# A change to a kernel

A Trainium2 kernel in raw Bass. Each change is traced through the code before it is run; then its result is given, and at the end why.

## The inputs

From the reference program:

~~~python
D_MODEL = 1024
BATCH = 1
SEQ = 1024
DEPTH = 1
DEC_BATCH = 8
DEC_SEQ = 8
PAST_LEN = 8192
PAGE_SIZE = 128
N_META = 16
H_A = 4
DK_A = 128
DV_A = 128
D_QK_A = H_A * DK_A
D_A = H_A * DV_A
D_QKV_A = 2 * D_QK_A + D_A
CONV_A = 4
H_B = 8
P_B = 64
D_B = H_B * P_B
G_B = 2
N_B = 128
D_XBC = D_B + 2 * G_B * N_B
CONV_B = 4
D_C = 512
CONV_C = 3
D_MIX = D_A + D_B + D_C
CHUNK = 64
PROJ_SPLITS = (D_QKV_A, D_A, H_A, H_A, D_XBC, D_B, H_B, D_C, D_C, D_C)
D_PROJ = D_QKV_A + D_A + 2 * H_A + D_XBC + D_B + H_B + 3 * D_C
N_EGROUPS = 4
EXP_PER_GROUP = 4
N_EXPERTS = N_EGROUPS * EXP_PER_GROUP
TOP_K = 2
D_FF_E = 256
EPS = 1e-6
kernel_name = "hymba_gdn_ssd_shortconv_hmoe_step"
~~~

The reference program's inputs, by name, type and shape:

~~~text
x_prompt: float32 [1, 1024, 1024]
x_sample: float32 [8, 8, 1024]
state_gdn: float32 [1, 8, 4, 128, 128]
state_gdn_conv: float32 [1, 8, 3, 1536]
state_ssd: float32 [1, 8, 8, 64, 128]
state_ssd_conv: float32 [1, 8, 3, 1024]
state_sconv: float32 [1, 8, 2, 512]
meta_tokens: float32 [16, 1024]
norm1_w: float32 [1, 1024]
w_in: float32 [1, 1024, 5136]
conv_a_w: float32 [1, 4, 1536]
a_log_a: float32 [1, 4]
dt_bias_a: float32 [1, 4]
onorm_a_w: float32 [1, 128]
conv_b_w: float32 [1, 4, 1024]
conv_b_b: float32 [1, 1024]
a_log_b: float32 [1, 8]
dt_bias_b: float32 [1, 8]
d_skip_b: float32 [1, 8]
onorm_b_w: float32 [1, 512]
conv_c_w: float32 [1, 3, 512]
w_out: float32 [1, 1536, 1024]
norm2_w: float32 [1, 1024]
w_router_g: float32 [1, 1024, 4]
w_router_e: float32 [1, 1024, 16]
w_gate: float32 [1, 16, 1024, 256]
w_up: float32 [1, 16, 1024, 256]
w_down: float32 [1, 16, 256, 1024]
final_norm_w: float32 [1024]
~~~

## The kernel

This version passes the check below. Parts that the changes do not touch are left out, as marked.

~~~python
from contextlib import ExitStack
import numpy as np
import concourse.bass as bass
from concourse import mybir
F32 = mybir.dt.float32
F32R = mybir.dt.float32r
ALU = mybir.AluOpType
ACT = mybir.ActivationFunctionType
AX = mybir.AxisListType
P = 128
D = 1024
KD = D // P
N_META, SEQ = 16, 1024
TP = N_META + SEQ
NSEQ, LSEQ = 8, 8
TS = NSEQ * LSEQ
T = TP + TS
NT, TW = 3, T // 3
HA, DK = 4, 128
HB, PB, GB, NB = 8, 64, 2, 128
CH = 104
# ... lines 22 to 30 left out
NE, NG, EPG, FF, TOPK = 16, 4, 4, 256, 2
NMIX = 12
# ... lines 33 to 35 left out
ROW_G = 32
# ... lines 37 to 46 left out
    def sb(self, name, shape, dt=F32):
        return self.stack.enter_context(self.nc.sbuf_tensor(name, shape, dt))
# ... lines 49 to 64 left out
        self.io, self.hn, self.g_dram = io, hn, g_dram
# ... lines 66 to 94 left out
        gr, rows_a, step = self.gr, self.rows_a, self.act_step
# ... lines 96 to 205 left out
        sums = ps[:, 0, :, 0:TW]
# ... lines 207 to 557 left out
    def __init__(self, m, name, names, before=()):
        self.sem, self.names, self.n, self.before = m.sem(name), names, len(names), list(before)
# ... lines 560 to 564 left out
def bc(col, n):
    return col.unsqueeze(2).to_broadcast([col.shape[0], col.shape[1], n])
R_G, R_SSD, R_Q, R_K, R_B, NROWS = 0, 4, 12, 16, 20, 24
class Columns:
# ... lines 569 to 572 left out
    def of(self, c, n=CH):
        a, b = self.a[0:n, c], self.b[0:n, c]
        return dict(ssd=a[:, 1, HA:NR], sub=a[:, 2, 0:HA], add=a[:, 3, 0:HA], dt=b[:, 1, HA:NR],
                    kd=self.er[0:n, c, 0:HA], xd=self.xd[0:n, c], root=self.root[0:n, c])
# ... lines 577 to 585 left out
def recurrence_phase(nc, io, qkv, x, bcs, rows, columns, ahead, g_dram, masks, xbc_dram):
    L, HP, HPG = CH, HA // 2, HB // GB
    queries, keys, values = qkv
    rows_a, rows_b, rows_c = rows
    with ExitStack() as stack:
# ... lines 591 to 594 left out
        decayed = m.sem("rc_decayed")
# ... lines 596 to 600 left out
        def sb(name, shape):
            return m.sb("rc_" + name, shape)
        heads = [L, HA, L]
        CB = 4
# ... lines 605 to 607 left out
        gb, eb = sb("gb", [L, NROWS - R_SSD, L]), sb("eb", [P, R_B, L])
        dec_t, dec = sb("dect", [L, R_B - R_SSD, L]), sb("dec", [L, 2 * HA, L])
        kd, vb, rhs, drhs = (sb(n, [L, HA, DK]) for n in ("kd", "vb", "rhs", "drhs"))
        M16, mt, lm = sb("m16", heads), sb("mt", heads), sb("lm", heads)
        m2, m2t, m4, m4t, m8 = (sb(n, heads) for n in ("m2", "m2t", "m4", "m4t", "m8"))
        r0, r1, r2, r3 = (sb(n, heads) for n in ("r0", "r1", "r2", "r3"))
        y, yt, y2, y2t, y4 = m2, m2t, m4, m4t, m8
        vv, z1, z2 = r0, r1, r2
        qkt, qg, kg = sb("qkt", heads), sb("qg", [P, HA, L]), sb("kg", [P, HA, L])
        w, S, S1 = sb("w", [L, HA, DK]), sb("s", [P, HA, DK]), sb("s1", [P, HA, DK])
        bt, xdt, xdd = sb("bt", [L, GB, NB]), sb("xdt", [L, HB, PB]), sb("xdd", [L, HB, PB])
        cbt, egs, yst = sb("cbt", [L, HB, L]), sb("egs", [P, 4, L]), sb("yst", [P, 4, L])
        SS, SS1, skip = sb("ss", [P, HB, PB]), sb("ss1", [P, HB, PB]), sb("skip", [P, 4])
        ps = m.ps("rc_ps", [P, 8, 512])
        bank = [ps[:, i, :] for i in range(8)]
        X, Y, Z = (5, 0), (6, 1), (7, 2)
        K, V, KK, QK = bank[1], bank[2], bank[3], bank[4]
        def sq_(b, n=HP):
            return b[0:L, 0:n * L].rearrange("p (h t) -> p h t", h=n)
        def wide(b, n=HP):
            return b[0:L, 0:n * DK].rearrange("p (h t) -> p h t", h=n)
        def tall(b):
            return b[:, 0:HP * L].rearrange("p (h t) -> p h t", h=HP)
        kk_ps = sq_(KK, HA)
        xt_ps = KK[0:L, :].rearrange("p (h t) -> p h t", t=PB)
        cb_ps = QK[0:L, 0:GB * L].rearrange("p (g t) -> p g t", g=GB)
# ... lines 634 to 636 left out
        full, ident, neg_t, neg = masks[:, 0, :], masks[0:L, 0, 0:L], masks[0:L, 1, 0:L], masks[0:L, 2, 0:L]
# ... lines 638 to 647 left out
        def waiter(eng):
            def wait(steps, c, name):
                if c >= 0:
                    eng.wait_ge(steps.sem, steps.at(c, name))
            return wait
        block = stack.enter_context(nc.Block())
        @block.sync
        def _(sp):
# ... lines 656 to 664 left out
            def load_eb(c):
# ... lines 666 to 668 left out
                cut = slice(c * CH, (c + 1) * CH)
# ... lines 670 to 675 left out
            sp.dma_start(skip[:], io["d_skip"]).then_inc(const_loaded, 16)
            load_gs(0)
            sp.wait_ge(rows_done, 5)
            sp.dma_start(g_dram[R_K:R_B], rows_a[96:96 + HA, :]).then_inc(rows_sent, 16)
            sp.dma_start(g_dram[R_B:], rows_a[64:64 + HA, :]).then_inc(rows_sent, 16)
            sp.dma_start(g_dram[R_Q:R_K], rows_b[96:96 + HA, :]).then_inc(rows_sent, 16)
# ... lines 682 to 684 left out
            for c in range(1, NCH):
# ... lines 686 to 688 left out
                if c == 3:
                    sp.dma_start(ahead.gb[:], g_dram[:, TP:T].partition_broadcast(P)).then_inc(ahead.gb_loaded, 16)
            wait(v, NCH - 1, "s1")
            sp.dma_start(io["new_gdn_p"], S[:]).then_inc(moved, 16)
            sp.dma_start(io["new_ssd_p"], SS[:]).then_inc(moved, 16)
            sp.wait_ge(moved, 32)
        @block.gpsimd
        def _(pool):
            wait = waiter(pool)
            def gdn_tables(c):
                col = columns.of(c)
                wait(v, c - 1, "lm")
                wait(v, c - 1, "qkt")
                pool.wait_ge(gg_loaded, 16 * (c + 1))
                pool.tensor_tensor(dec_q, gb_q, bc(col["sub"], L), ALU.subtract).then_inc(q.sem, 1)
                pool.tensor_tensor(dec_k, gb_k, bc(col["sub"], L), ALU.subtract).then_inc(q.sem, 1)
# ... lines 705 to 708 left out
                pool.tensor_tensor(dec_16, bc(col["add"], L), gb_b, ALU.subtract).then_inc(q.sem, 1)
# ... lines 710 to 712 left out
            def ssd_tables(c):
                wait(v, c - 1, "cbt")
                pool.wait_ge(gs_loaded, 16 * (c + 1))
                pool.tensor_tensor(dec_s, gb_s, bc(columns.of(c)["ssd"], L), ALU.subtract).then_inc(q.sem, 1)
                wait(q, c, "s")
                pool.tensor_tensor(dec_s, dec_s, over(neg_t, HB), ALU.add).then_inc(q.sem, 1)
            pool.wait_ge(dve_set, 12)
            pool.wait_ge(cols_done, 1)
            def decay(c):
                wait(a, c, "eb_g")
                wait(v, c - 1, "s1")
                wait(v, c - 1, "ss")
                pool.tensor_tensor(S1[:], S[:], eb[:, R_G:R_SSD, L - 1:L].to_broadcast([P, HA, DK]), ALU.mult
                                   ).then_inc(decayed, 1)
                pool.tensor_tensor(SS1[:], SS[:], eb[:, R_SSD:R_Q, L - 1:L].to_broadcast([P, HB, PB]), ALU.mult
                                   ).then_inc(decayed, 1)
# ... lines 729 to 737 left out
        def _(act):
            wait = waiter(act)
            def copy(dst, src):
                act.copy(dst, src).then_inc(a.sem, 1)
# ... lines 742 to 744 left out
            def exp(dst):
                act.activation(dst, dst, ACT.Exp).then_inc(a.sem, 1)
# ... lines 747 to 759 left out
            def scaled(dst, src, col):
                for h in range(HA):
                    ins = act.activation(dst[:, h, :], src[:, h, :], ACT.Copy, scale=col[:, h:h + 1])
                ins.then_inc(a.sem, 1)
            act.wait_ge(dve_set, 12)
            for c in range(NCH + 1):
                n = CH if c < NCH else TS
                act.wait_ge(turned, c + 1)
                at = bank[c % CB][0:n, :].rearrange("p (r c) -> p r c", c=32)
                act.copy(columns.a[0:n, c], at[:, 0:4, 0:NR])
                act.copy(columns.b[0:n, c], at[:, 5:10:4, 0:NR]).then_inc(cols_done, 1)
# ... lines 771 to 778 left out
            for c in range(NCH):
                col = columns.of(c)
# ... lines 781 to 816 left out
        def _(dve):
            wait = waiter(dve)
            def tt_(dst, x, z, op):
                dve.tensor_tensor(dst, x, z, op).then_inc(v.sem, 1)
# ... lines 821 to 827 left out
            dve.memset(eps[:], DK * EPS).then_inc(dve_set, 1)
            dve.memset(S[:], 0.0).then_inc(dve_set, 1)
            dve.memset(SS[:], 0.0).then_inc(dve_set, 1)
# ... lines 831 to 849 left out
            for c in range(NCH):
                col = columns.of(c)
# ... lines 852 to 854 left out
                def take(name, dst, bank_of, g, view=sq_):
                    wait(p, c, f"{name}{g}")
                    dve.tensor_copy(dst[:, pair(g), :], view(bank[bank_of[g]])).then_inc(v.sem, 1)
# ... lines 858 to 861 left out
                wait(p, c, "kk")
# ... lines 863 to 870 left out
                wait(p, c, "qk")
# ... lines 872 to 877 left out
                wait(p, c, "xt")
# ... lines 879 to 886 left out
                for g in range(GB):
                    hs = slice(g * HPG, (g + 1) * HPG)
                    ins = dve.tensor_tensor(cbt[:, hs, :], cb_ps[:, g:g + 1, :].to_broadcast([L, HPG, L]),
                                            dec_s[:, hs, :], ALU.mult)
                ins.then_inc(v.sem, 1)
                wait(p, c, "ks")
                wait(a, c, "vb")
# ... lines 894 to 898 left out
                wait(p, c, "sy_state")
                wait(a, c, "egs")
                tt_(yst[:], ys_ps, egs[:], ALU.mult)
                wait(p, c, "sy")
                for n in range(4):
                    xn = x[:, n:n + 1, c * CH:(c + 1) * CH]
                    ins = dve.scalar_tensor_tensor(xn, xn, skip[:, n:n + 1], sy_ps[:, n:n + 1, :], ALU.mult, ALU.add)
                ins.then_inc(v.sem, 1)
                wait(v, c, "sy")
# ... lines 908 to 910 left out
                wait(p, c, "sds")
                dve.wait_ge(decayed, 2 * c + 2)
# ... lines 913 to 917 left out
                for g in range(2):
                    wait(p, c, f"ds{g}")
# ... lines 920 to 922 left out
        def _(pe):
            wait = waiter(pe)
# ... lines 925 to 928 left out
            def turn(dst, src, n):
                for h in range(n):
                    mm = pe.transpose(dst[:, h, :], src[:, h, :], full)
                mm.then_inc(p.sem, 1)
            def prod(b, lhs, rhs_, g, view=sq_):
                products(view(bank[b]), lhs, rhs_, range(g * HP, (g + 1) * HP)).then_inc(p.sem, 1)
# ... lines 935 to 947 left out
            for c in range(NCH):
# ... lines 949 to 955 left out
                products(sq_(QK, HA), kc, qc, all_heads).then_inc(p.sem, 1)
                for g, (b, bt_) in enumerate(((Y[0], Z[0]), (X[1], X[0]))):
                    wait(v, c, f"mt{g}")
# ... lines 959 to 973 left out
                wait(v, c, "qkt")
                for g in range(GB):
                    pe.transpose(bt_ps[:, g, :], bcc[:, g, :], full)
                for g in range(GB):
                    mm = pe.matmul(cb_ps[:, g, :], bcc[:, g, :], bcc[:, GB + g, :], start=True, stop=True)
                mm.then_inc(p.sem, 1)
                for g in range(2):
                    wait(a, c, f"m4_{g}")
                    wait(v, c, f"r1_{g}")
                    prod(Y[g], m4t, m4, g)
                    prod(Z[g], m4, r1, g)
                wait(v, c, "kg")
                wait(a, c, "m8_1")
                products(wide(K, HA), kg, S, all_heads).then_inc(p.sem, 1)
                for g in range(2):
                    wait(v, c, f"r2_{g}")
                    prod(X[g], m8, r2, g)
                for g in range(2):
                    wait(v, c, f"r3_{g}")
                    prod(Z[g], r3, lm, g)
                    prod(X[g], lm, r3, g)
                for n in range(4):
                    mm = pe.matmul(ys_ps[:, n, :], SS[:, 2 * n:2 * n + 2, :].rearrange("p h t -> p (h t)"),
                                   bcc[:, GB + n // 2, :], start=True, stop=True)
                mm.then_inc(p.sem, 1)
                wait(v, c, "cbt")
                for h in range(HB):
                    half = slice((h % 2) * PB, (h % 2 + 1) * PB)
                    mm = pe.matmul(sy_ps[half, h // 2, :], xdt[:, h, :], cbt[:, h, :], start=True, stop=True)
                mm.then_inc(p.sem, 1)
                W = HPG * PB
                wait(a, c, "bt")
                for g in range(GB):
                    mm = pe.matmul(QK[:, g * W:(g + 1) * W], bt[:, g, :],
                                   xdd[:, g * HPG:(g + 1) * HPG, :].rearrange("p h t -> p (h t)"), start=True, stop=True)
                mm.then_inc(p.sem, 1)
                for g in range(2):
                    wait(a, c, f"y{g}")
                    wait(v, c, f"yt{g}")
                    wait(v, c, ("sy_state", "rhs")[g])
                    prod(Y[g], yt, y, g)
                    prod(Z[g], y, yt, g)
                wait(v, c, "sy")
                products(wide(KK, HA), r3, rhs, all_heads).then_inc(p.sem, 1)
                for g in range(2):
                    wait(a, c, f"y2t{g}")
                    wait(v, c, f"vv{g}")
                    prod(Y[g], y2t, y2, g)
                    prod(X[g], y2, vv, g)
                for g in range(2):
                    wait(a, c, f"y4_{g}")
                    wait(v, c, f"z1_{g}")
                    prod(Z[g], y4, z1, g)
                o = [tall(bank[X[g]]) for g in range(2)]
                wait(v, c, "qg")
                for h in range(HA):
                    pe.matmul(o[h // HP][:, h % HP, :], S[:, h, :], qg[:, h, :], start=(h % HP == 0), stop=False)
                wait(a, c, "rhs")
                for g in range(2):
                    wait(v, c, f"z2_{g}")
                    prod(Y[g], z2, drhs, g, wide)
                turn(wide(V, HA), tokens(values, min(c + 1, NCH - 1)), HA)
                for g in range(2):
                    wait(v, c, f"w{g}")
                    for h in range(g * HP, (g + 1) * HP):
                        mm = pe.matmul(o[g][:, h % HP, :], w[:, h, :], qkt[:, h, :], start=False, stop=(h % HP == HP - 1))
                    mm.then_inc(p.sem, 1)
                    if g == 0:
# ... lines 1042 to 1060 stand in the diff
        m = Memory(nc, stack)
        p, v, a = Steps(m, "ds_pe", SAM_PE), Steps(m, "ds_dve", SAM_DVE), Steps(m, "ds_act", SAM_ACT)
        q = Steps(m, "ds_pool", SAM_POOL)
        gb, gb_loaded = ahead.gb, ahead.gb_loaded
        state_moved, sstate_moved = m.sem("ds_state"), m.sem("ds_sstate")
        skip_loaded, neg_set = m.sem("ds_skipl"), m.sem("ds_neg")
# ... lines 1067 to 1086 stand in the diff
            return bank[i][0:L, 0:HA * L].rearrange("p (h t) -> p h t", h=HA)
        def wide(i):
            return bank[i][0:L, :].rearrange("p (h t) -> p h t", h=HA)
        def tall(i):
# ... lines 1091 to 1103 stand in the diff
        @block.sync
        def _(sp):
# ... lines 1106 to 1127 stand in the diff
            def copy(dst, src):
                act.copy(dst, src).then_inc(a.sem, 1)
            def exp(dst, src):
                act.activation(dst, src, ACT.Exp).then_inc(a.sem, 1)
            wait(v, "neg_b")
            exp(dec[:], dec[:])
            act.wait_ge(gb_loaded, 16)
# ... lines 1135 to 1162 stand in the diff
            tt_(dec[:], dec[:], over(neg, HA), ALU.add)
            tt_(dec_k, gb[0:L, R_K:R_B], bc(col["sub"], L), ALU.subtract)
# ... lines 1165 to 1177 stand in the diff
            wait(a, "dec_t")
            dve.scalar_tensor_tensor(mt[:], sq_(3), -1.0, dec_k, ALU.mult, ALU.mult).then_inc(v.sem, 1)
            wait(v, "mt")
            tt_(r0[:], mt[:], over(ident, HA), ALU.add)
            wait(p, "v")
# ... lines 1183 to 1192 stand in the diff
            wait(p, "cb")
            for g in range(GB):
                hs = slice(g * HPG, (g + 1) * HPG)
# ... lines 1196 to 1263 stand in the diff
            def each(dst, lhs, rhs_):
                for h in range(HA):
                    mm = pe.matmul(dst[:, h, :], lhs(h), rhs_(h), start=True, stop=True)
                mm.then_inc(p.sem, 1)
            def prod(dst, lhs, rhs_):
# ... lines 1269 to 1353 stand in the diff
SPARES = 4
NTILE = -(-T // P)
NL = NG + NE
MIX_ORDER = ((0, 0), (1, 0), (0, 1))
U32, I32 = mybir.dt.uint32, mybir.dt.int32
def in_turn(i):
    return (i % NG) * EPG + i // NG
def tile_rows(t):
    return min(P, T - t * P)
def mix_phase(nc, io, q, x, z_dram, yc_dram, masks, ones, lg, h2_dram, x2_dram):
    LAND = 3
    with ExitStack() as stack:
        m = Memory(nc, stack)
        w_r = [m.sb(f"o_w{i}", [P, KD, NMIX, P], F32R) for i in ("hi", "lo")]
        mixed = [m.sb(f"o_mix{i}", [P, 2, NMIX, P], F32R) for i in ("hi", "lo")]
        land = m.sb("o_land", [P, LAND, NMIX * P])
        mix, z, xt = m.sb("o_mix", [P, NMIX, P]), m.sb("o_z", [P, 8, P]), m.sb("o_xt", [P, KD, P])
        sq, h2t, w2r = m.sb("o_sq", [P, 8, P]), m.sb("o_h2t", [P, KD, P]), m.sb("o_w2r", [P, D])
        wr, ow, yw = m.sb("o_wr", [P, KD, NL]), m.sb("o_ow", [P, 1]), m.sb("o_yw", [P, 4])
        eps, rs = m.sb("o_eps", [P, 1]), m.sb("o_rs", [P, NTILE, 1])
        rows_of = land[:].rearrange("p a c -> p (a c)")
        x2, h2 = rows_of[:, 0:D], [rows_of[:, (1 + b) * D:(2 + b) * D] for b in range(2)]
        ps_x = m.ps("o_psx", [P, 2, 2, 512])
        ps_a, ps_b, ps_h = m.ps("o_psa", [P, 512]), m.ps("o_psb", [P, 512]), m.ps("o_psh", [P, 2, 512])
        w_loaded = [m.sem(f"o_w{b}") for b in range(LAND)]
# ... lines 1379 to 1388 left out
        def cols(t):
            return slice(t * P, t * P + tile_rows(t))
        @block.sync
        def _(sp):
# ... lines 1393 to 1403 left out
            def load_xt(t):
                sp.dma_start(xt[:, :, 0:tile_rows(t)], io["xT"][:, :, cols(t)]).then_inc(xt_loaded, 16)
# ... lines 1406 to 1425 left out
        def _(pool):
            for t in range(NTILE):
# ... lines 1428 to 1430 left out
                if t == 0:
                    for i in range(SPARES):
                        pool.dma_start(x2_dram[T + i * P:T + (i + 1) * P, :], x2).then_inc(x2_sent, 16)
# ... lines 1434 to 1439 left out
        def _(act):
# ... lines 1441 to 1450 left out
            def roots(t):
# ... lines 1452 to 1454 left out
                act.activation(sq[:, 0:4, 0:n], ps_a[:, 0:4 * n].rearrange("p (h t) -> p h t", h=4), ACT.Sqrt,
                               scale=1.0 / DK, bias=eps[:]).then_inc(rooted, 1)
                act.wait_ge(summed, 2 * t + 2)
                act.activation(sq[:, 4:6, 0:n], ps_b[:, 0:2 * n].rearrange("p (h t) -> p h t", h=2), ACT.Sqrt,
                               scale=0.5 / DK, bias=eps[:]).then_inc(rooted, 1)
# ... lines 1460 to 1466 left out
            def norm(t):
# ... lines 1468 to 1471 left out
                act.copy(x2[0:n].rearrange("p (h c) -> p h c", h=2), ps_x[0:n, t % 2]).then_inc(x2_taken, 1)
# ... lines 1473 to 1478 left out
            def turn(t):
                n = tile_rows(t)
                act.wait_ge(turned, 2 * t + 1)
                act.copy(h2t[:, :, 0:n], ps_h[:, :, 0:4 * n].rearrange("p h (k c) -> p h k c", k=4)
                         if n == P else ps_h[:, :, :].rearrange("p h (k c) -> p h k c", k=4)[:, :, :, 0:n]
                         ).then_inc(h2t_done, 1)
# ... lines 1485 to 1504 left out
        def _(dve):
# ... lines 1506 to 1518 left out
            def scale(t):
# ... lines 1520 to 1531 left out
                for j in range(4):
                    ins = dve.scalar_tensor_tensor(mix[:, 4 + j, 0:n], mix[:, 4 + j, 0:n], yw[:, j:j + 1],
                                                   sq[:, 4 + j // 2, 0:n], ALU.mult, ALU.mult)
                ins.then_inc(scaled, 1)
# ... lines 1536 to 1578 left out
        def _(pe):
# ... lines 1580 to 1611 left out
            def turn(t):
                n = tile_rows(t)
                pe.wait_ge(h2_done, t + 1)
                if t:
                    pe.wait_ge(h2t_done, t)
                for k in range(KD):
                    mm = pe.transpose(ps_h[:, k // 4, (k % 4) * P:(k % 4) * P + n], h2[t % 2][0:n, k * P:(k + 1) * P],
                                      masks[0:n, 0, 0:n])
                mm.then_inc(turned, 1)
# ... lines 1621 to 1653 left out
def expert_phase(nc, io, ex, lg, idx_in, idx_out, slot_w, tab, masks, ones, h2_dram, x2_dram):
    R, YB, IN_FLIGHT = NBLK, 3, 3
    NT9, NK = NTILE, TOPK * NTILE
    with ExitStack() as stack:
# ... lines 1658 to 1662 left out
        at = [m.sb(f"e_at{i}", [P, 2, 2, P], F32R) for i in ("hi", "lo")]
# ... lines 1664 to 1672 left out
        flat = win[:].rearrange("p a k f -> p (a k f)")
# ... lines 1674 to 1677 left out
        def sb(name, *shape, dt=F32):
            return m.sb("r_" + name, [P, *shape], dt)
        mx, e, s, pt, eq, hot = (sb("mx", NT9, 1), sb("e", NT9, NG), sb("s", NT9, 1), sb("pt", NT9, 1),
                                 sb("eq", NT9, NG), sb("hot", NT9, NG))
        prod, ls = sb("prod", NT9, NG, EPG), sb("ls", NT9, EPG)
        hots, vals = [sb(f"hot{k}", NT9, EPG) for k in range(2)], [sb(f"v{k}", NT9, 1) for k in range(2)]
        both, sel = sb("both", TOPK, NT9, NE), sb("sel", NT9, NE)
        tok_i, tok, valid = sb("toki", NT9, dt=I32), sb("tok", NT9), sb("valid", NT9, 1)
        lane_i, lane, step_i, step = sb("lanei", P, dt=I32), sb("lane", P), sb("stepi", NBLK + 1, dt=I32), sb("step", NBLK + 1)
        upto, restart, counts = sb("upto", P), sb("restart", NE, NT9), sb("counts", NE, NT9)
        incl, gt, n_blocks, ended, base = (sb("incl", NE, NT9), sb("gt", NE, NT9), sb("nblk", NE), sb("ended", NE),
                                           sb("base", NE))
# ... lines 1690 to 1712 left out
        def _(sp):
# ... lines 1714 to 1750 left out
        def _(pool):
# ... lines 1752 to 1765 left out
            for i in range(1, NE - 1, 2):
                ins = pool.memset(alt[:, i:i + 1], -1.0)
# ... lines 1768 to 1784 left out
        def _(pe):
# ... lines 1786 to 1940 left out
            def wide(ap, n):
                return ap.to_broadcast([P, NT9, n])
# ... lines 1943 to 2104 left out
        masks = m.sb("masks", [P, 7, P])
# ... lines 2106 to 2117 left out
                bcs = mi.sb("bcs", [P, 4, T])
# ... lines 2119 to 2143 left out
        np.eye(P, dtype=np.float32),
# ... lines 2145 to 2159 left out
    at = {}
# ... lines 2161 to 2163 left out
        at[name] = w[:, start:start + n]
# ... lines 2165 to 2180 left out
    io = {
        "xT": tokens.T.reshape(KD, P, T).transpose(1, 0, 2),
        "masks": mask_constants(),
        "norm1_w": columns(f("norm1_w")[0]), "norm2_w": columns(f("norm2_w")[0]),
        "w_gates": gates.reshape(KD, P, P).transpose(1, 0, 2), "gate_bias": bias, "gate_alog": alog,
        "w_in": stationary(blocks, NCONV + NZ + 3 * NC),
# ... lines 2187 to 2209 left out
    io = {n: nc.dram_tensor("in_" + n, a.shape, F32, kind="ExternalInput").ap() for n, a in arrays.items()}
# ... lines 2211 to 2226 left out
~~~

## The check

Each version is built for the chip and then run in the instruction-level simulator with its race detector on. The run must end, and the outputs must be finite and agree with the reference within bounds. A version can fail by a data race, a semaphore race, a deadlock, NaN or inf, wrong values, a read of memory that it has not written, or a refusal by the build. The simulator fills memory that was never written with NaN and refuses most reads of bytes that still belong to an earlier tile.

## Change 1, to the kernel above

~~~diff
--- before.py
+++ after.py
@@ -1042,19 +1042,18 @@
                         wait(v, c, "ss")
                     products((KK, QK)[g][:, 0:HP * DK].rearrange("p (h t) -> p h t", h=HP), kd, w,
                              range(g * HP, (g + 1) * HP)).then_inc(p.sem, 1)
-SAM_PE = ["kk", "k", "v", "qk", "m2", "m2t", "bt", "xt", "cb", "ks_state", "m4", "r1", "ks", "o_state", "r2",
-          "w", "sy_state", "sy", "o"] + [f"ds{h}" for h in range(HA)] + ["sds0_0", "sds0_1", "sds1_0", "sds1_1"]
-SAM_DVE = ["sub_b", "neg_b", "sub_k", "sub_q", "sub_s", "neg_k", "neg_qs", "kg", "qg", "m", "mt", "r0", "vb", "qkt",
-           "kd", "m2t", "xdt", "xdd", "cbt", "cs", "r1", "rhs", "r2"] + [f"decayed{h}" for h in range(HA)] + ["w"] + [
-           f"spread{h}" for h in range(HA)] + ["sspread0", "ss_decayed", "o", "sy_skip", "sy"] + [
-           f"s{h}" for h in range(HA)] + ["sspread1_0", "sspread1_1", "ss0_0", "ss0_1", "ss1_0", "ss1_1"]
-SAM_ACT = ["dec", "eb", "dec_t", "m2", "bt", "ks_state", "m4", "o_state", "sy_state"]
-SAM_POOL = ["k_st", "v_st", "b_st", "x_st"]
+SAM_PE = ["kk", "k", "v", "qk", "m2", "m2t", "xt", "bt", "cb", "m4", "r1", "states", "r2", "sy", "sy_state", "w", "o",
+          "y", "sds0_0", "sds1_0", "sds0_1", "sds1_1"] + [f"ds{h}" for h in range(HA)]
+SAM_DVE = ["sub_b", "neg_b", "sub_k", "sub_q", "sub_s", "neg_k", "neg_qs"] + [f"fan{h}" for h in range(HA)] + [
+           "m", "mt", "r0", "vb", "qkt", "c_fan", "m2t", "kd", "xdt", "xdd", "cbt", "r1", "sspread", "rhs", "r2", "yst", "w"] + [
+           f"spread{h}" for h in range(HA)] + ["ss0_0", "ss1_0", "ss0_1", "ss1_1", "o", "sy"] + [f"s{h}" for h in range(HA)]
+SAM_ACT = ["dec", "eb", "dec_t", "egt0", "egt1", "m2", "bt", "m4", "o_state"]
+SAM_POOL = ["clear", "clear_c"] + [f"decayed{h}" for h in range(HA)] + ["ss_decayed0", "ss_decayed1"]
 class Ahead:
     def __init__(self, m):
         self.gb, self.gb_loaded = m.sb("ds_gb", [P, NROWS, TS]), m.sem("ds_gb")
 def sampled_phase(nc, io, qkv, x, bcs, columns, ahead, masks):
-    L, HPG = TS, HB // GB
+    L, HPG, HALF = TS, HB // GB, NSEQ // 2
     queries, keys, values = qkv
     W = HPG * PB
     with ExitStack() as stack:
@@ -1067,20 +1066,20 @@
         def sb(name, shape):
             return m.sb("ds_" + name, shape)
         heads = [L, HA, L]
-        kst, vst, bst, xst = sb("kst", [P, HA, L]), sb("vst", [P, HA, L]), sb("bst", [P, GB, L]), sb("xst", [P, 4, L])
         eb = sb("eb", [P, R_B, L])
         dec_t, dec, neg_k = sb("dect", [L, R_B - R_SSD, L]), sb("dec", heads), sb("negk", [L, L])
-        kg, kd, vb = sb("kg", [P, HA, L]), sb("kd", [L, HA, DK]), sb("vb", [L, HA, DK])
-        qkt, qg = sb("qkt", heads), sb("qg", [P, HA, L])
+        kd, vb = sb("kd", [L, HA, DK]), sb("vb", [L, HA, DK])
+        qkt = sb("qkt", heads)
         M, mt, r0, r1 = (sb(x, heads) for x in ("m", "mt", "r0", "r1"))
         m2, m2t = sb("m2", heads), sb("m2t", heads)
         m4, r2, rhs, w = M, m2t, vb, vb
-        S, spread = sb("s", [P, NSEQ, HA, DK]), sb("spread", [L, HA, NSEQ, DK])
-        kst2, yst = sb("kst2", [P, HA, L]), sb("yst", [P, HA, L])
-        ost = kst2
+        S, SS = sb("s", [P, NSEQ, HA, DK]), sb("ss", [P, NSEQ, HB, PB])
+        fan, c_fan = sb("fan", [P, HA * NSEQ * P + 2 * L]), sb("cfan", [P, GB * NSEQ * L + L])
+        spread = fan[0:L, 0:HA * HALF * DK].rearrange("p (h b t) -> p h b t", h=HA, b=HALF)
+        sspread, seq_in_half = sb("sspread", [L, GB, HALF, W]), sb("seqin", [L, HALF])
+        ost, yst, egt = sb("ost", [P, HA, DK]), sb("yst", [P, HPG, PB]), sb("egt", [P, HPG])
         bt, xdt, xdd = sb("bt", [L, GB, NB]), sb("xdt", [L, HB, PB]), sb("xdd", [L, HB, PB])
-        cbt, cs, skip = sb("cbt", [L, HB, L]), sb("cs", [P, HB, L]), sb("skip", [P, 4])
-        SS, sspread = sb("ss", [P, NSEQ, HB, PB]), sb("sspread", [L, NSEQ, W])
+        cbt, skip = sb("cbt", [L, HB, L]), sb("skip", [P, 4])
         bank = [m.ps(f"ds_ps{i}", [P, 512]) for i in range(8)]
         col = columns.of(NCH, TS)
         def sq_(i):
@@ -1091,13 +1090,21 @@
             return bank[i][:, 0:HA * L].rearrange("p (h t) -> p h t", h=HA)
         xt_ps = bank[2][0:L, :].rearrange("p (h t) -> p h t", t=PB)
         cb_ps = bank[3][0:L, 0:GB * L].rearrange("p (g t) -> p g t", g=GB)
+        states_ps = bank[0][:].rearrange("p (h t) -> p h t", h=HA)
+        sy_state_ps = bank[1][:, 0:W].rearrange("p (h t) -> p h t", h=HPG)
         full, ident, neg_t, neg = masks[:, 0, :], masks[0:L, 0, 0:L], masks[0:L, 4, 0:L], masks[0:L, 5, 0:L]
-        seq_of = masks[0:TS, 6, 0:NSEQ].unsqueeze(2)
         dec_s, dec_q, dec_k = dec_t[:, 0:HB], dec_t[:, HB:HB + HA], dec_t[:, HB + HA:]
+        SDS, DS = (((4, 6), (0, 5)), ((1, 7), (4, 6))), ((0, 5), (1, 7), (2, 3), (4, 6))
+        halves = [slice(i * HALF * LSEQ, (i + 1) * HALF * LSEQ) for i in range(2)]
         def over(mask, n):
             return mask.unsqueeze(1).to_broadcast([L, n, L])
         def sampled(ap):
             return ap[..., TP:T]
+        def by_seq(ap):
+            return ap.rearrange("p (b t) -> p b t", t=LSEQ)
+        def fanned(ap, base, window):
+            step = window + LSEQ
+            return ap[:, base:base + NSEQ * step].rearrange("p (b s) -> p b s", s=step)[:, :, 0:LSEQ]
         def waiter(eng):
             return lambda steps, name: eng.wait_ge(steps.sem, steps.at(0, name))
         block = stack.enter_context(nc.Block())
@@ -1106,22 +1113,38 @@
             wait = waiter(sp)
             sp.dma_start(S[:], io["state_gdn"]).then_inc(state_moved, 16)
             sp.dma_start(skip[:], io["d_skip"]).then_inc(skip_loaded, 16)
+            sp.dma_start(SS[:], io["state_ssd"]).then_inc(sstate_moved, 16)
+            sp.wait_ge(sstate_moved, 16)
+            def of_pass(ap, i):
+                return ap.rearrange("p (s b) h t -> p s b (h t)", s=2)[:, :, 2 * i:2 * i + 2]
+            for i in range(2):
+                wait(v, f"ss1_{i}")
+                sp.dma_start(of_pass(io["new_ssd_s"], i), of_pass(SS[:], i)).then_inc(sstate_moved, 16)
             sp.wait_ge(state_moved, 16)
-            sp.dma_start(SS[:], io["state_ssd"]).then_inc(sstate_moved, 16)
-            wait(v, f"s{HA - 1}")
-            sp.dma_start(io["new_gdn_s"], S[:]).then_inc(state_moved, 16)
-            for half in range(2):
-                seqs = slice(4 * half, 4 * half + 4)
-                wait(v, f"ss1_{half}")
-                sp.dma_start(io["new_ssd_s"][:, seqs], SS[:, seqs]).then_inc(sstate_moved, 16)
-            sp.wait_ge(state_moved, 32)
+            for h in range(HA):
+                wait(v, f"s{h}")
+                sp.dma_start(io["new_gdn_s"][:, :, h], S[:, :, h]).then_inc(state_moved, 16)
             sp.wait_ge(sstate_moved, 48)
+            sp.wait_ge(state_moved, 16 * (HA + 1))
         @block.gpsimd
         def _(pool):
-            pool.tensor_copy(kst[:], sampled(keys)).then_inc(q.sem, 1)
-            pool.tensor_copy(vst[:], sampled(values)).then_inc(q.sem, 1)
-            pool.tensor_copy(bst[:], sampled(bcs[:, 0:GB])).then_inc(q.sem, 1)
-            pool.tensor_copy(xst[:], sampled(x)).then_inc(q.sem, 1)
+            wait = waiter(pool)
+            pool.memset(fan[:], 0.0).then_inc(q.sem, 1)
+            pool.memset(c_fan[:], 0.0).then_inc(q.sem, 1)
+            last = eb[:, R_G:R_Q, :].rearrange("p h (b t) -> p h b t", t=LSEQ)[:, :, :, LSEQ - 1:LSEQ]
+            wait(a, "eb")
+            pool.wait_ge(state_moved, 16)
+            wait(p, "states")
+            for h in range(HA):
+                pool.tensor_tensor(S[:, :, h, :], S[:, :, h, :], last[:, R_G + h].to_broadcast([P, NSEQ, DK]), ALU.mult
+                                   ).then_inc(q.sem, 1)
+            pool.wait_ge(sstate_moved, 16)
+            wait(p, "sy_state")
+            for g in range(GB):
+                hs = slice(g * HPG, (g + 1) * HPG)
+                pool.tensor_tensor(SS[:, :, hs, :], SS[:, :, hs, :],
+                                   last[:, R_SSD + g * HPG:R_SSD + (g + 1) * HPG].rearrange("p h b t -> p b h t").to_broadcast(
+                                       [P, NSEQ, HPG, PB]), ALU.mult).then_inc(q.sem, 1)
         @block.scalar
         def _(act):
             wait = waiter(act)
@@ -1135,28 +1158,23 @@
             exp(eb[:, 0:R_B], gb[:, 0:R_B])
             wait(v, "neg_qs")
             exp(dec_t[:], dec_t[:])
+            for g in range(GB):
+                exp(egt[g * L:(g + 1) * L, :], col["ssd"][:, g * HPG:(g + 1) * HPG])
             wait(p, "m2")
             copy(m2[:], sq_(6))
             wait(p, "bt")
             copy(bt[:], bank[6][0:L, 0:GB * NB].rearrange("p (g s) -> p g s", g=GB))
-            wait(p, "ks_state")
-            copy(kst2[:], tall(0))
             wait(p, "m4")
             copy(m4[:], sq_(7))
-            wait(p, "o_state")
-            copy(ost[:], tall(4))
-            wait(p, "sy_state")
-            copy(yst[:], tall(1))
+            wait(p, "states")
+            copy(ost[L:2 * L], states_ps[L:2 * L])
         @block.vector
         def _(dve):
             wait = waiter(dve)
             def tt_(dst, x, z, op):
                 dve.tensor_tensor(dst, x, z, op).then_inc(v.sem, 1)
-            def spread_xdd(g, b0, n):
-                flat = xdd[:, g * HPG:(g + 1) * HPG, :].rearrange("p h t -> p (h t)").unsqueeze(1)
-                tt_(sspread[:, b0:b0 + n], flat.to_broadcast([TS, n, W]),
-                    seq_of[:, b0:b0 + n].to_broadcast([TS, n, W]), ALU.mult)
             dve.scalar_tensor_tensor(neg_k[:], ident, NEG, neg_t, ALU.mult, ALU.add).then_inc(neg_set, 1)
+            dve.tensor_tensor(seq_in_half[:], masks[0:L, 6, 0:HALF], masks[0:L, 6, HALF:NSEQ], ALU.add).then_inc(neg_set, 1)
             dve.wait_ge(gb_loaded, 16)
             tt_(dec[:], bc(col["add"], L), gb[0:L, R_B:], ALU.subtract)
             wait(v, "sub_b")
@@ -1165,13 +1183,17 @@
             tt_(dec_q, gb[0:L, R_Q:R_K], bc(col["sub"], L), ALU.subtract)
             tt_(dec_s, gb[0:L, R_SSD:R_Q], bc(col["ssd"], L), ALU.subtract)
             wait(v, "sub_k")
-            dve.wait_ge(neg_set, 1)
+            dve.wait_ge(neg_set, 2)
             tt_(dec_k, dec_k, over(neg_k[:], HA), ALU.add)
             wait(v, "sub_s")
             tt_(dec_t[:, 0:NR], dec_t[:, 0:NR], over(neg_t, NR), ALU.add)
             wait(a, "eb")
-            tt_(kg[:], sampled(keys), eb[:, R_K:R_B], ALU.mult)
-            tt_(qg[:], sampled(queries), eb[:, R_Q:R_K], ALU.mult)
+            wait(q, "clear")
+            for h in range(HA):
+                for i, (src, row) in enumerate(((keys, R_K), (queries, R_Q))):
+                    ins = dve.tensor_tensor(fanned(fan, h * NSEQ * P + i * L, P), by_seq(src[:, h, TP:T]),
+                                            by_seq(eb[:, row + h, :]), ALU.mult)
+                ins.then_inc(v.sem, 1)
             wait(a, "dec")
             wait(p, "kk")
             dve.scalar_tensor_tensor(M[:], sq_(3), -1.0, dec[:], ALU.mult, ALU.mult).then_inc(v.sem, 1)
@@ -1183,10 +1205,14 @@
             tt_(vb[:], wide(2), bc(col["root"], DK), ALU.mult)
             wait(p, "qk")
             tt_(qkt[:], sq_(4), dec_q, ALU.mult)
+            wait(q, "clear_c")
+            for g in range(GB):
+                ins = dve.tensor_copy(fanned(c_fan, g * NSEQ * L, L), by_seq(bcs[:, GB + g, TP:T]))
+            ins.then_inc(v.sem, 1)
+            wait(p, "m2t")
+            dve.tensor_copy(m2t[:], sq_(5)).then_inc(v.sem, 1)
             wait(p, "k")
             tt_(kd[:], wide(1), bc(col["kd"], DK), ALU.mult)
-            wait(p, "m2t")
-            dve.tensor_copy(m2t[:], sq_(5)).then_inc(v.sem, 1)
             wait(p, "xt")
             tt_(xdt[:], xt_ps, bc(col["dt"], PB), ALU.mult)
             tt_(xdd[:], xt_ps, bc(col["xd"], PB), ALU.mult)
@@ -1196,68 +1222,54 @@
                 ins = dve.tensor_tensor(cbt[:, hs, :], cb_ps[:, g:g + 1, :].to_broadcast([L, HPG, L]),
                                         dec_s[:, hs, :], ALU.mult)
             ins.then_inc(v.sem, 1)
-            for g in range(GB):
-                hs = slice(g * HPG, (g + 1) * HPG)
-                ins = dve.tensor_tensor(cs[:, hs, :], sampled(bcs[:, GB + g:GB + g + 1]).to_broadcast([P, HPG, L]),
-                                        eb[:, R_SSD + g * HPG:R_SSD + (g + 1) * HPG, :], ALU.mult)
-            ins.then_inc(v.sem, 1)
             wait(p, "r1")
             tt_(r1[:], sq_(5), r0[:], ALU.add)
+            wait(v, "xdd")
+            for g in range(GB):
+                flat = xdd[:, g * HPG:(g + 1) * HPG, :].rearrange("p h t -> p (h t)").unsqueeze(1)
+                ins = dve.tensor_tensor(sspread[:, g], flat.to_broadcast([L, HALF, W]),
+                                        seq_in_half[:].unsqueeze(2).to_broadcast([L, HALF, W]), ALU.mult)
+            ins.then_inc(v.sem, 1)
             wait(v, "vb")
-            wait(p, "ks")
-            tt_(rhs[:], vb[:], wide(7), ALU.subtract)
+            wait(p, "states")
+            tt_(rhs[:], vb[:], states_ps[0:L], ALU.subtract)
             wait(v, "r1")
             wait(p, "r2")
             tt_(r2[:], sq_(5), r1[:], ALU.add)
-            def last_of(h):
-                return eb[:, R_G + h, :].rearrange("p (b t) -> p b t", t=LSEQ)[:, :, LSEQ - 1:LSEQ]
-            dve.wait_ge(state_moved, 16)
-            wait(p, "o_state")
-            for h in range(HA):
-                tt_(S[:, :, h, :], S[:, :, h, :], last_of(h).to_broadcast([P, NSEQ, DK]), ALU.mult)
+            wait(a, "egt1")
+            wait(p, "sy_state")
+            tt_(yst[:], sy_state_ps, bc(egt[:], PB), ALU.mult)
             wait(p, "w")
             dve.tensor_copy(w[:], wide(7)).then_inc(v.sem, 1)
             wait(v, "w")
             for h in range(HA):
-                tt_(spread[:, h], w[:, h, :].unsqueeze(1).to_broadcast([TS, NSEQ, DK]),
-                    seq_of.to_broadcast([TS, NSEQ, DK]), ALU.mult)
-            spread_xdd(0, 0, NSEQ)
-            dve.wait_ge(sstate_moved, 16)
-            wait(p, "sy_state")
-            last = eb[:, R_SSD:R_Q, :].rearrange("p h (b t) -> p b h t", t=LSEQ)[:, :, :, LSEQ - 1:LSEQ]
-            tt_(SS[:], SS[:], last.to_broadcast([P, NSEQ, HB, PB]), ALU.mult)
-            wait(a, "o_state")
+                tt_(spread[:, h], w[:, h, :].unsqueeze(1).to_broadcast([L, HALF, DK]),
+                    seq_in_half[:].unsqueeze(2).to_broadcast([L, HALF, DK]), ALU.mult)
+            for i in range(2):
+                for g in range(GB):
+                    wait(q, f"ss_decayed{g}")
+                    wait(p, f"sds{g}_{i}")
+                    for half in range(2):
+                        b = HALF * half + 2 * i
+                        new = SS[:, b:b + 2, g * HPG:(g + 1) * HPG, :]
+                        ins = dve.tensor_tensor(new, bank[SDS[i][g][half]][:].rearrange("p (b h t) -> p b h t", b=2, t=PB),
+                                                new, ALU.add)
+                    ins.then_inc(v.sem, 1)
             wait(p, "o")
-            tt_(sampled(queries), tall(2), ost[:], ALU.add)
-            wait(p, "sy")
+            dve.tensor_copy(sampled(queries), tall(2)).then_inc(v.sem, 1)
+            wait(p, "y")
             dve.wait_ge(skip_loaded, 16)
             for n in range(4):
                 xn = sampled(x[:, n:n + 1])
-                ins = dve.scalar_tensor_tensor(xn, xn, skip[:, n:n + 1], tall(0)[:, n:n + 1, :], ALU.mult, ALU.add)
+                ins = dve.scalar_tensor_tensor(xn, xn, skip[:, n:n + 1], tall(3)[:, n:n + 1, :], ALU.mult, ALU.add)
             ins.then_inc(v.sem, 1)
-            wait(a, "sy_state")
-            wait(v, "sy_skip")
-            tt_(sampled(x), sampled(x), yst[:], ALU.add)
             for h in range(HA):
-                wait(v, f"decayed{h}")
+                wait(q, f"decayed{h}")
                 wait(p, f"ds{h}")
                 for half in range(2):
-                    old = S[:, 4 * half:4 * half + 4, h, :]
-                    ins = dve.tensor_tensor(old, bank[(h % 2) * 2 + 4 + half][:].rearrange("p (b t) -> p b t", t=DK), old,
-                                            ALU.add)
+                    old = S[:, HALF * half:HALF * half + HALF, h, :]
+                    ins = dve.tensor_tensor(old, bank[DS[h][half]][:].rearrange("p (b t) -> p b t", t=DK), old, ALU.add)
                 ins.then_inc(v.sem, 1)
-            for half in range(2):
-                wait(p, f"sds0_{half}")
-                spread_xdd(1, 4 * half, 4)
-            wait(v, "ss_decayed")
-            for g in range(GB):
-                for half in range(2):
-                    wait(p, f"sds{g}_{half}")
-                    for j in range(2 * half, 2 * half + 2):
-                        new = SS[:, 2 * j:2 * j + 2, g * HPG:(g + 1) * HPG, :]
-                        ins = dve.tensor_tensor(new, bank[4 * g + j][:].rearrange("p (b h t) -> p b h t", b=2, t=PB), new,
-                                                ALU.add)
-                    ins.then_inc(v.sem, 1)
         @block.tensor
         def _(pe):
             wait = waiter(pe)
@@ -1269,85 +1281,89 @@
                 each(dst, lambda h: lhs[:, h, :], lambda h: rhs_[:, h, :])
             def turn(dst, src, ident_):
                 for h in range(HA):
-                    mm = pe.transpose(dst[:, h, :], src[:, h, :], ident_)
+                    mm = pe.transpose(dst[:, h, :], src[:, h, TP:T], ident_)
                 mm.then_inc(p.sem, 1)
-            def with_states(dst, src):
-                for h in range(HA):
-                    for b in range(NSEQ):
-                        cut = slice(b * LSEQ, (b + 1) * LSEQ)
-                        mm = pe.matmul(dst[:, h, cut], S[:, b, h, :], src[:, h, cut], start=True, stop=True)
-                mm.then_inc(p.sem, 1)
-            wait(q, "k_st")
-            prod(sq_(3), kst, kst)
-            turn(wide(1), kst, full)
-            wait(q, "v_st")
-            turn(wide(2), vst, full)
-            each(sq_(4), lambda h: kst[:, h, :], lambda h: queries[:, h, TP:T])
+            each(sq_(3), lambda h: keys[:, h, TP:T], lambda h: keys[:, h, TP:T])
+            turn(wide(1), keys, full)
+            turn(wide(2), values, full)
+            each(sq_(4), lambda h: keys[:, h, TP:T], lambda h: queries[:, h, TP:T])
             wait(v, "mt")
             prod(sq_(6), mt, M)
             prod(sq_(5), M, mt)
-            wait(q, "x_st")
+            wait(v, "vb")
+            for n in range(4):
+                mm = pe.transpose(bank[2][0:L, n * P:(n + 1) * P], x[:, n, TP:T], full)
+            mm.then_inc(p.sem, 1)
             wait(a, "m2")
             for g in range(GB):
-                mm = pe.transpose(bank[6][0:L, g * NB:(g + 1) * NB], bst[:, g, :], full)
-            mm.then_inc(p.sem, 1)
-            wait(v, "vb")
-            for n in range(4):
-                mm = pe.transpose(bank[2][0:L, n * P:(n + 1) * P], xst[:, n, :], full)
+                mm = pe.transpose(bank[6][0:L, g * NB:(g + 1) * NB], bcs[:, g, TP:T], full)
             mm.then_inc(p.sem, 1)
             for g in range(GB):
-                mm = pe.matmul(cb_ps[:, g, :], bst[:, g, :], bcs[:, GB + g, TP:T], start=True, stop=True)
+                mm = pe.matmul(cb_ps[:, g, :], bcs[:, g, TP:T], bcs[:, GB + g, TP:T], start=True, stop=True)
             mm.then_inc(p.sem, 1)
-            pe.wait_ge(state_moved, 16)
-            wait(v, "kg")
-            with_states(tall(0), kg)
             wait(v, "m2t")
             prod(sq_(7), m2t, m2)
             prod(sq_(5), m2, r0)
-            wait(a, "ks_state")
+            pe.wait_ge(state_moved, 16)
+            for h in range(HA):
+                wait(v, f"fan{h}")
+                for b in range(NSEQ):
+                    at = (h * NSEQ + b) * P
+                    mm = pe.matmul(states_ps[:, h, :], fan[:, at:at + P], S[:, b, h, :], start=(h == 0 and b == 0),
+                                   stop=(b == NSEQ - 1), skip_group_check=True)
+            mm.then_inc(p.sem, 1)
             wait(a, "m4")
-            turn(wide(7), kst2, full)
-            wait(v, "qkt")
-            with_states(tall(4), qg)
             wait(v, "r1")
             prod(sq_(5), m4, r1)
+            wait(v, "cbt")
+            for h in range(HB):
+                half = slice((h % 2) * PB, (h % 2 + 1) * PB)
+                mm = pe.matmul(tall(3)[half, h // 2, :], xdt[:, h, :], cbt[:, h, :], start=(h < 2), stop=False,
+                               skip_group_check=True)
+            mm.then_inc(p.sem, 1)
+            pe.wait_ge(sstate_moved, 16)
+            wait(v, "kd")
+            for b in range(NSEQ):
+                for g in range(GB):
+                    at = (g * NSEQ + b) * L
+                    mm = pe.matmul(sy_state_ps[g * L:(g + 1) * L], c_fan[:, at:at + L], SS[:, b, g * HPG:(g + 1) * HPG, :],
+                                   start=(b == 0), stop=(b == NSEQ - 1))
+            mm.then_inc(p.sem, 1)
+            wait(v, "rhs")
             wait(v, "r2")
             prod(wide(7), r2, rhs)
-            pe.wait_ge(sstate_moved, 16)
-            wait(v, "cs")
-            for h in range(HB):
-                half = slice((h % 2) * PB, (h % 2 + 1) * PB)
-                for b in range(NSEQ):
-                    cut = slice(b * LSEQ, (b + 1) * LSEQ)
-                    mm = pe.matmul(tall(1)[half, h // 2, cut], SS[:, b, h, :], cs[:, h, cut], start=True, stop=True)
-            mm.then_inc(p.sem, 1)
-            for h in range(HB):
-                half = slice((h % 2) * PB, (h % 2 + 1) * PB)
-                mm = pe.matmul(tall(0)[half, h // 2, :], xdt[:, h, :], cbt[:, h, :], start=True, stop=True)
-            mm.then_inc(p.sem, 1)
             wait(v, "w")
-            prod(tall(2), w, qkt)
+            for h in range(HA):
+                pe.matmul(tall(2)[:, h, :], w[:, h, :], qkt[:, h, :], start=(h == 0), stop=False, skip_group_check=True)
             wait(a, "o_state")
             for h in range(HA):
+                mm = pe.matmul(tall(2)[:, h, :], ost[L:2 * L, h, :], masks[L:2 * L, 0, L:2 * L], start=False, stop=True,
+                               skip_group_check=True)
+            mm.then_inc(p.sem, 1)
+            wait(v, "yst")
+            for n in range(4):
+                rows = slice(n // 2 * L, (n // 2 + 1) * L)
+                mm = pe.matmul(tall(3)[:, n, :], yst[rows, n % 2 * 2:n % 2 * 2 + 2, :].rearrange("p h t -> p (h t)"),
+                               masks[rows, 0, rows], start=False, stop=True, skip_group_check=True)
+            mm.then_inc(p.sem, 1)
+            wait(v, "sspread")
+            wait(a, "bt")
+            for i in range(2):
+                for g in range(GB):
+                    if (i, g) == (1, 1):
+                        wait(v, "ss0_0")
+                    for half in range(2):
+                        mm = pe.matmul(bank[SDS[i][g][half]][:], bt[halves[half], g, :],
+                                       sspread[halves[half], g, 2 * i:2 * i + 2].rearrange("p b t -> p (b t)"),
+                                       start=True, stop=True)
+                    mm.then_inc(p.sem, 1)
+            for h in range(HA):
                 wait(v, f"spread{h}")
-                if h >= 2:
-                    wait(v, f"s{h - 2}")
+                wait(v, ("ss1_0", "ss0_1", "sy", "ss1_1")[h])
                 for half in range(2):
-                    mm = pe.matmul(bank[(h % 2) * 2 + 4 + half][:], kd[:, h, :],
-                                   spread[:, h, 4 * half:4 * half + 4, :].rearrange("p b t -> p (b t)"),
-                                   start=True, stop=True)
+                    mm = pe.matmul(bank[DS[h][half]][:], kd[halves[half], h, :],
+                                   spread[halves[half], h].rearrange("p b t -> p (b t)"), start=True, stop=True)
                 mm.then_inc(p.sem, 1)
-            wait(v, "sy")
-            wait(v, "sspread0")
-            for g in range(GB):
-                for half in range(2):
-                    if g:
-                        wait(v, f"s{HA - 1}")
-                        wait(v, f"sspread1_{half}")
-                    for j in range(2 * half, 2 * half + 2):
-                        mm = pe.matmul(bank[4 * g + j][:], bt[:, g, :],
-                                       sspread[:, 2 * j:2 * j + 2, :], start=True, stop=True)
-                    mm.then_inc(p.sem, 1)
 BLK = 128
 NBLK = (TOPK * T - 2) // BLK + NE
 SLOTS = NBLK * BLK
~~~

### Trace

1. Hunks in order.
   - Name lists: SAM_PE, SAM_DVE, SAM_ACT and SAM_POOL are rewritten, and `HALF = 4` is added.
   - Buffers: the kst/vst/bst/xst/kg/qg/cs copies go. `fan`, `c_fan`, `sspread`, `seq_in_half`, `ost`, `yst` and `egt` arrive, and `spread` becomes a view of `fan`.
   - PSUM views: states in bank 0, sy_state in bank 1, tables SDS and DS; helpers `fanned` and `by_seq`.
   - SP: SS is loaded early and stored in two passes; S is stored per head.
   - Pool: two memsets, then the decays of S and SS.
   - ACT: egt exponentials and the ost copy.
   - DVE: fans, sspread, yst, halved spreads and the new SS and S sums.
   - PE: keys, values and x used in place; fanned state products; accumulation in banks 2 and 3; K=32 products.

2. Do the names match the increments?
   - PE: kk, k, v, qk, m2, m2t, xt, bt, cb, then `prod(sq_(7)...)` m4, `prod(sq_(5), m2, r0)` r1, states, r2, sy, sy_state, w, o, y. The loop over i, g then gives sds0_0, sds1_0, sds0_1, sds1_1, and ds0..3 follow. This is the list.
   - DVE: seven decay steps, four fans, m, mt, r0, vb, qkt, c_fan, m2t, kd, xdt, xdd, cbt, r1, sspread, rhs, r2, yst, w, four spreads, ss0_0, ss1_0, ss0_1, ss1_1, o, sy, four s. Equal.
   - ACT has nine increments for nine names, and Pool has 2+4+2 for eight.

3. Do the fans index correctly? `step = window + LSEQ` is 136 for fan.
   - For h=0, i=0, sequence b lands at 136b, which is column 8b of window b at 128b.
   - For h=3, i=1 the slice ends at 3072+64+1088 = 4224, the exact size of fan. Its last write ends at 4096, inside head 3's windows, so no head spills into the next.
   - c_fan: step 72, last slice 512+576 = 1088, its exact size.
   - Zeros come from the Pool memsets. DVE waits "clear" and "clear_c", and PE waits `fan{h}` or "kd", which follows c_fan.

4. Are the state products right? Each matmul takes 128 columns of fan. Rows 0:64 give key states and rows 64:128 give query states, as [token, value].
   - Bank 0 holds 4×128 fp32, one full bank. Only h=0, b=0 starts. The Trainium skill's PSUM page says a start clears the bits of the whole bank over the written quadrants, so later heads overwrite first and then add.
   - sy_state starts once for each g on partitions 0:64 and 64:128. Those are separate quadrants, so neither start clears the other's bits.

5. Does bank 3 add correctly? `start=(h < 2)` starts each partition half once; h=2..7 find clear bits and overwrite. The y products then have `start=False` on columns already written, so they add.
   - n=2 uses yst rows 64:128, heads 0:2 of group 1, against the identity at masks[64:128, 0, 64:128]. Those are heads 4 and 5, correct for channel block 2.
   - Bank 2 does the same with ost[64:128].

6. Does egt hold what eb's SSD rows held? dec_s is gb row minus `col["ssd"]`, so the column is the same quantity with tokens on partitions. The exponentials write partitions 0:64 and 64:128, the layout of sy_state. DVE waits "egt1".

7. Are banks reused safely?
   - Bank 3: kk is read before "vb", which PE awaits before cb; sy waits "cbt".
   - Bank 1: sy_state waits "kd"; sds0_1 follows the wait on "yst".
   - Bank 0: rhs and o_state are both awaited before sds1_0.
   - Bank 5: r2 is awaited. Bank 7: "m4", then "w". Bank 6: "bt".
   - Bank 4/6 reuse waits "ss0_0". ds0 on (0,5) waits ss1_0; ds1 on (1,7) waits ss0_1; ds2 on (2,3) waits sy, which follows o; ds3 on (4,6) waits ss1_1.
   - ACT and DVE may read bank 0 together, but on partitions 64:128 and 0:64, different quadrants.

8. Could spread overwrite fan while PE reads it? Spread covers columns 0:2048 of partitions 0:64. DVE has waited p "w", whose count includes states, and `wait(v, "w")` covers its own earlier fan writes. Closed.

9. S and SS hazards: Pool waits "states" before decaying S and "sy_state" before SS. DVE waits `ss_decayed{g}` and `decayed{h}`. Stores wait ss1_0, ss1_1 and s0..s3. For i=1, half=1, b=6, and `of_pass` sends sequences 2, 3, 6, 7. Agreed.

10. Semaphores: sstate_moved goes 16, then up to 48; state_moved goes 16, then up to 80. SP passes 16 before issuing any store, and the other waits for 16 precede the work those stores depend on. neg_set reaches 2, as its wait asks.

11. Is there a cycle? PE reaches sy_state needing r1, cbt and kd, none of which wait on later PE work. DVE then does rhs (states), r2 and yst (sy_state). PE does w, and DVE copies w. PE does o and y, then the first three sds. DVE's ss0_0 needs Pool, which needs only states and sy_state from PE. PE's (1,1) waits ss0_0. No cycle.

12. Row tiles: y for n=0,1 sits on rows 0:64 and for n=2,3 on rows 64:128, all into bank 3. Bank 2 likewise takes w (rows 0:64) and then ost (rows 64:128). The skill's PSUM page warns that different row tiles writing one bank and quadrant together collide on the chip. It also has MATMULs completing in program order, and all these are on one queue. Whether the checker models this overlap is not shown. It stays an open risk. The sds and ds halves use separate banks.

13. Space: removed buffers total 34304 bytes per partition; added ones total 16896+4352+8192+16+2048+1024+16 = 32544. It shrinks. K=32 operands start together at partition 0 or 32, and the K=64 pairs at 0 or 64. Pool touches only SBUF.

14. Forecast: names, indices, bank reuse and waits all close. The riskiest new access is spread over fan, closed by `wait(p, "w")`. The remaining doubt is the row-tile sharing of banks 2 and 3, possible but not shown to be checked. A pass is the likelier result.

Verdict before the run: it passes the check (chance of passing: 75 in 100).

### Result

The version failed with a data race.

~~~text
PsumBankConflict: PSUM bank conflict (core 0): PE WRITE(ds_ps2) and the earlier PE WRITE(ds_ps2) both use PSUM bank 2, partitions 0-31, and nothing orders them: the earlier instruction is PE instruction #4365 and engine PE is only synchronized with PE instructions through #4361. PSUM collision: two Tensor Engine matmuls from different row tiles (stationary operands at SBUF partitions 0 and 64, tiling mode 64x128) write the same PSUM bank quadrant (partitions 0-127 and 0-127) without ordering. The PE array runs different row tiles of one tiling mode concurrently; on trn2 this is NRT error 1004 (PSUM_COLLISION) at 4 or more fp32 columns per matmul and silently wrong sums at 1-2 columns.
Prior Instruction I-5492 :  PE Matmult out=[dt.float32@ds_ps2_set+192:[[512, 128], [1, 64]]] in=[dt.float32@ds_qkt_set+192:[[256, 64], [1, 64]], dt.float32@ds_vb_set+384:[[512, 64], [1, 128]]] start_tensor_calc=False stop_tensor_calc=False tile_size=(64, 128) tile_position=(0, 0) 
Current Instruction I-5494 :  PE Matmult wait:S[ds_act]>=9 out=[dt.float32@ds_ps2_set:[[512, 128], [1, 64]]] in=[dt.float32@masks_set+57408:[[896, 64], [1, 64]], dt.float32@ds_ost_set+32768:[[512, 64], [1, 128]]] start_tensor_calc=False stop_tensor_calc=True tile_size=(64, 128) tile_position=(64, 0) 
~~~

## Trying a fix

Step 12 found this. I-5492 is the last `w`/`qkt` product (row 0), I-5494 the first `ost` product (row 64); PE is synchronized only through #4361. Each row-tile switch needs a PE wait, also in bank 3 between `n=1` and `n=2`.

~~~diff
--- before.py
+++ after.py
@@ -1043,6 +1043,6 @@
                     products((KK, QK)[g][:, 0:HP * DK].rearrange("p (h t) -> p h t", h=HP), kd, w,
                              range(g * HP, (g + 1) * HP)).then_inc(p.sem, 1)
-SAM_PE = ["kk", "k", "v", "qk", "m2", "m2t", "xt", "bt", "cb", "m4", "r1", "states", "r2", "sy", "sy_state", "w", "o",
-          "y", "sds0_0", "sds1_0", "sds0_1", "sds1_1"] + [f"ds{h}" for h in range(HA)]
+SAM_PE = ["kk", "k", "v", "qk", "m2", "m2t", "xt", "bt", "cb", "m4", "r1", "states", "r2", "sy", "sy_state", "w", "o_new", "o",
+          "y_low", "y", "sds0_0", "sds1_0", "sds0_1", "sds1_1"] + [f"ds{h}" for h in range(HA)]
 SAM_DVE = ["sub_b", "neg_b", "sub_k", "sub_q", "sub_s", "neg_k", "neg_qs"] + [f"fan{h}" for h in range(HA)] + [
            "m", "mt", "r0", "vb", "qkt", "c_fan", "m2t", "kd", "xdt", "xdd", "cbt", "r1", "sspread", "rhs", "r2", "yst", "w"] + [
@@ -1335,5 +1335,7 @@
             wait(v, "w")
             for h in range(HA):
-                pe.matmul(tall(2)[:, h, :], w[:, h, :], qkt[:, h, :], start=(h == 0), stop=False, skip_group_check=True)
+                mm = pe.matmul(tall(2)[:, h, :], w[:, h, :], qkt[:, h, :], start=(h == 0), stop=False, skip_group_check=True)
+            mm.then_inc(p.sem, 1)
+            wait(p, "o_new")
             wait(a, "o_state")
             for h in range(HA):
@@ -1343,4 +1345,7 @@
             wait(v, "yst")
             for n in range(4):
+                if n == 2:
+                    mm.then_inc(p.sem, 1)
+                    wait(p, "y_low")
                 rows = slice(n // 2 * L, (n // 2 + 1) * L)
                 mm = pe.matmul(tall(3)[:, n, :], yst[rows, n % 2 * 2:n % 2 * 2 + 2, :].rearrange("p h t -> p (h t)"),
~~~

Each wait needs only increments already issued by PE, so it adds no cycle, and it orders the row-0 writes of banks 2 and 3 before the row-64 writes. Two increments match two new names placed in issue order, so later named waits shift together. The `sds` and `ds` halves use separate banks. No memory is added. The remaining risk is a fault hidden behind this one, such as the two interleaved `sy_state` groups in bank 1. Chance of passing: 82 in 100.

The patched version passed the check.

The run confirms that the two PE waits end the reported conflict and that the shifted counts still match; the patched version was not run on a chip. The patch cures the fault, and gives up the overlap of row tiles at both switches. The bank 3 wait was not tested alone. "Each row-tile switch needs a PE wait" is too wide: the `sds` and `ds` halves switch row tiles without one, in separate banks.

## Why change 1 failed

Two matmuls from different row tiles of one tiling mode that write one bank and quadrant need a wait or an explicit drain between them, even on disjoint columns. The message states this, and the PSUM page of the Trainium skill leaves that ordering to software. `wait(a, "o_state")` does not supply it: the ACT copy waits for "states", issued before the w product. Before the change bank 2 took no `ost` product; DVE added `ost` afterwards.

On a chip. The page measured error 1004 at four or more fp32 columns; these write 64 each, so by that measurement a run on the chip can end in that error.

The trace in hindsight. Step 12 named the right banks and lines but weighed them wrongly. It set the page's collision warning against "MATMULs completing in program order" and left the case as an open risk. Step 14 then forecast a pass; its statement that the waits all close is false for PE's own writes to bank 2.

Completion in order does not keep two matmuls apart. The TensorE page of the Trainium skill shows matmuls on different row groups starting about 4 ns apart. The printed operands `w[:, h, :]` and `ost[L:2 * L, h, :]`, with no wait on PE's own w product between them, decide it before the run.

The second place step 12 named is bank 3, where the y loop goes from `rows` 0:64 at n = 1 to 64:128 at n = 2 with no wait between. By the same rule it would likely be refused too, but no run tested it alone; the patched version waits there on "y_low". The earlier `sy` matmuls in `tall(3)` are already ordered, since PE waits for "yst", which follows "sy_state". The byte sums of step 13 recount correctly.

To carry over. When a change makes matmuls with K below 128 write into one PSUM bank, whether they accumulate or use disjoint columns, compare the start partitions of their stationary operands: different row tiles of one tiling mode on a shared bank and quadrant need a wait or an explicit drain between them, since queue order is not enough.
